# A change to a kernel

A Trainium2 kernel in Tile for eight cores. Each change is traced through the code before it is run; then its result is given, and at the end why.

## The inputs

From the reference program:

~~~python
D_MODEL = 2048
BATCH = 1
SEQ = 256
DEPTH = 1
PLE_DIM = 256
R_HEADS = 16
R_HEAD = 64
R_WIDTH = R_HEADS * R_HEAD
DECAY_LORA = 64
AAA_LORA = 64
GATE_LORA = 160
R_GN_EPS = 64e-5
RWKV_COLS = 3 * R_WIDTH + DECAY_LORA + AAA_LORA + GATE_LORA
M_HEADS = 8
M_QK = 64
M_V = 128
M_WIDTH = M_HEADS * M_V
CONV_K = 4
CHUNK = 128
M_NORM_EPS = 1e-6
MLSTM_COLS = 2 * M_HEADS * M_QK + 2 * M_WIDTH + 2 * M_HEADS
GATE_COLS = 2 * D_MODEL
IN_COLS = RWKV_COLS + MLSTM_COLS + GATE_COLS
N_GROUPS = 4
EXPERTS_PER_GROUP = 8
N_EXPERTS = N_GROUPS * EXPERTS_PER_GROUP
TOP_K = 2
D_EXPERT = 512
MOE_BLOCK = 128
LN_EPS = 1e-5
ALPHA = (2 * DEPTH) ** 0.25
BETA = (8 * DEPTH) ** -0.25
kernel_name = 'hybrid_rwkv7_mlstm_hmoe_block'
F32 = jnp.float32
~~~

The reference program's inputs, by name, type and shape, before any split over the cores:

~~~text
x: bfloat16 [1, 256, 2048]
p: bfloat16 [1, 1, 256, 256]
w_in: bfloat16 [1, 2048, 10544]
mu_shift: bfloat16 [1, 3360]
w0: bfloat16 [1, 1024]
w_w2: bfloat16 [1, 64, 1024]
a0: bfloat16 [1, 1024]
w_a2: bfloat16 [1, 64, 1024]
w_g2: bfloat16 [1, 160, 1024]
k_k: bfloat16 [1, 1024]
k_a: bfloat16 [1, 1024]
r_k: bfloat16 [1, 16, 64]
lnx_w: bfloat16 [1, 1024]
lnx_b: bfloat16 [1, 1024]
conv_w: bfloat16 [1, 4, 1024]
conv_b: bfloat16 [1, 1024]
i_bias: bfloat16 [1, 8]
f_bias: bfloat16 [1, 8]
mh_w: bfloat16 [1, 1024]
b_gate: bfloat16 [1, 4096]
w_br: bfloat16 [1, 1024, 2048]
w_bm: bfloat16 [1, 1024, 2048]
w_out: bfloat16 [1, 2048, 2048]
ln1_w: bfloat16 [1, 2048]
ln1_b: bfloat16 [1, 2048]
w_rg: bfloat16 [1, 2048, 4]
b_rg: bfloat16 [1, 4]
w_re: bfloat16 [1, 2048, 32]
b_re: bfloat16 [1, 32]
w_gate: bfloat16 [1, 32, 2048, 512]
w_up: bfloat16 [1, 32, 2048, 512]
w_down: bfloat16 [1, 32, 512, 2048]
w_pg: bfloat16 [1, 2048, 2048]
w_ple: bfloat16 [1, 256, 2048]
ln2_w: bfloat16 [1, 2048]
ln2_b: bfloat16 [1, 2048]
~~~

## The kernel

This version passes the check below. Parts that the changes do not touch are left out, as marked.

~~~python
import math
import contextlib
import concourse.bass as bass
import concourse.tile as tile
from concourse import mybir
F32 = mybir.dt.float32
BF = mybir.dt.bfloat16
U8 = mybir.dt.uint8
I32 = mybir.dt.int32
ACT = mybir.ActivationFunctionType
ALU = mybir.AluOpType
AX = ("core_a", "core_b", "hbm")
RG = [list(range(8))]
ALPHA = 2.0 ** 0.25
CDEC = 0.5 * math.exp(-0.5)
CAP = 64
NR = 17
def input_shard_spec():
    return {
        "w_w2": (None, None, AX), "w_a2": (None, None, AX), "w_g2": (None, None, AX),
        "w0": (None, AX), "a0": (None, AX), "k_k": (None, AX), "k_a": (None, AX),
        "lnx_w": (None, AX), "lnx_b": (None, AX), "r_k": (None, AX, None),
        "i_bias": (None, AX), "f_bias": (None, AX), "mh_w": (None, AX),
        "w_br": (None, None, AX), "w_bm": (None, None, AX), "w_out": (None, None, AX),
        "w_pg": (None, None, AX), "w_ple": (None, None, AX),
        "w_gate": (None, AX, None, None), "w_up": (None, AX, None, None),
        "w_down": (None, AX, None, None),
    }
def kernel(tc, ins, outs):
    nc = tc.nc
    V, S, G, PE, SY = nc.vector, nc.scalar, nc.gpsimd, nc.tensor, nc.sync
    ds = bass.ds
    pid = SY.partition_id()
    pid_g = G.partition_id()
    pid_v = V.partition_id()
    es = contextlib.ExitStack()
    with es:
        P = es.enter_context(tc.sbuf_pool(name="pers", bufs=1))
        RW = es.enter_context(tc.sbuf_pool(name="ring", bufs=11))
        PS = es.enter_context(tc.psum_pool(name="ps", bufs=4))
        QS = es.enter_context(tc.psum_pool(name="qs", bufs=2))
        GS = es.enter_context(tc.psum_pool(name="gs", bufs=2))
        esA = contextlib.ExitStack()
        W = esA.enter_context(tc.sbuf_pool(name="stage1", bufs=1))
        W2 = esA.enter_context(tc.sbuf_pool(name="stage1r", bufs=2))
        _n = [0]
        def ps(shape, dt=F32, pool=None):
            _n[0] += 1
            if pool is not None:
                return pool.tile(shape, dt, tag="q", name=f"ps{_n[0]}")
            return PS.tile(shape, dt, tag="ps", name=f"ps{_n[0]}")
        def sb(shape, dt, name, pool=P, tag=None):
            if tag:
                return pool.tile(shape, dt, name=name, tag=tag)
            return pool.tile(shape, dt, name=name)
        moe_ring = [None, 0]
        def ring(n=4096):
            _n[0] += 1
            if moe_ring[0] is not None:
                c = moe_ring[1]
                moe_ring[1] += 1
                if c in (10, 11, 22, 23):
                    return moe_ring[0].tile([128, n], BF, tag="w2", name=f"rw{_n[0]}")
            return RW.tile([128, n], BF, tag="w", name=f"rw{_n[0]}")
        def tt(out, a, b, op, eng=V):
            return eng.tensor_tensor(out=out, in0=a, in1=b, op=op)
        def ts(out, a, s1, s2, o0, o1=None, eng=V):
            if o1 is None:
                return eng.tensor_scalar(out=out, in0=a, scalar1=s1, scalar2=None, op0=o0)
            return eng.tensor_scalar(out=out, in0=a, scalar1=s1, scalar2=s2, op0=o0, op1=o1)
        def stt(out, a, s, b, o0, o1):
            return V.scalar_tensor_tensor(out=out, in0=a, scalar=s, in1=b, op0=o0, op1=o1)
        def act(out, in_, func, bias=None, scale=None):
            kw = {}
            if bias is not None:
                kw["bias"] = bias
            if scale is not None:
                kw["scale"] = scale
            return S.activation(out=out, in_=in_, func=func, **kw)
        def mm(out, lhsT, rhs, start, stop):
            PE.matmul(out, lhsT, rhs, start=start, stop=stop)
        nhalf = sb([128, 4], F32, "nhalf")
        V.memset(nhalf[:], -0.5)
        def rsqrt(name, out, x, n, eps, op=ALU.add, pool=None):
            xe = sb([128, n], F32, name + "xe", pool or W)
            ts(xe[:], x, eps, None, op)
            return tt(out, xe[:], nhalf[:, 0:n], ALU.pow, G)
# ... lines 88 to 90 left out
        idn = sb([128, 128], BF, "idn")
# ... lines 92 to 102 left out
        S.dma_start(out=prow[3:5, :], in_=ins["mu_shift"][0, 3072:3328].rearrange("(a b) -> a b", a=2))
        S.dma_start(out=prow[0:3, :], in_=ins["mu_shift"][0, 0:3072].rearrange("(a b) -> a b", a=3)[:, ds(S.partition_id() * 128, 128)])
        S.dma_start(out=wwa[0:64, :], in_=ins["w_w2"][0])
        S.dma_start(out=wwa[64:128, :], in_=ins["w_a2"][0])
# ... lines 107 to 124 left out
        def rowb(name, src, n):
            t = sb([128, n], BF, name)
            G.dma_start(out=t[:], in_=src.partition_broadcast(128))
            return t
# ... lines 129 to 131 left out
        def wcols(dst, col, n, q=4):
            for j in range(0, 16, q):
                SY.dma_start(out=dst[:, j:j + q, :], in_=w_in[0, j * 128:(j + q) * 128, ds(col, n)].rearrange("(j p) c -> p j c", p=128))
        LW = 288
# ... lines 136 to 196 left out
        V.tensor_copy(out=iot2[:], in_=io_t[:])
        V.tensor_copy(out=ios[:], in_=io_s[:])
        idf = sb([128, 128], F32, "idf")
        V.tensor_copy(out=idf[:], in_=idn[:])
# ... lines 201 to 211 left out
        V.tensor_copy(out=xr[:], in_=xr_i[:])
# ... lines 213 to 218 left out
        V.tensor_copy(out=cmask[:, 1, :], in_=gtm[:])
# ... lines 220 to 229 left out
        V.tensor_copy(out=MM0[:].rearrange("p c h t -> p (c h) t"), in_=idn[:].unsqueeze(1).to_broadcast([128, 4, 128]))
        V.tensor_copy(out=MT0[:].rearrange("p c h t -> p (c h) t"), in_=idn[:].unsqueeze(1).to_broadcast([128, 4, 128]))
        ET = sb([128, 2, 3, 2, 128], BF, "ET", W)
        T3 = sb([128, 2, 3, 2, 128], BF, "T3", W)
        KR = sb([128, 2, 2, 2, 128], BF, "KR", W)
# ... lines 235 to 237 left out
        def busy(n, after):
            p = ps([128, 512], pool=QS)
            with tc.issue_after(after.ins):
                for _ in range(n):
                    mm(p[:], idn[:], wpl[:].rearrange("p a b -> p (a b)"), True, True)
        def proj(w, c0, n, pool=None, after=None):
            if after is not None:
                with tc.issue_after(after.ins):
                    return proj(w, c0, n, pool)
            p = ps([n, 256], pool=pool)
            for j in range(16):
                wj = w[j // 8][:, j % 8, c0:c0 + n] if isinstance(w, list) else w[:, j, c0:c0 + n]
                last_mm[0] = PE.matmul(p[:], wj, xT[:, j, :], start=j == 0, stop=j == 15)
            return p
        def shift(name, p, mu, om_, n, odt=F32):
            rot = name in ("wa", "g1", "g2")
            zp = sb([n, 257], F32, name + "zp", W2, tag="zp")
            V.memset(zp[:, 0:1], 0.0)
            act(zp[:, 1:257], p, ACT.Copy, scale=mu)
            z = sb([n, 256], odt, name + "z", W2 if rot else W, tag="zt" if rot else None)
            stt(z[:], p, om_, zp[:, 0:256], ALU.mult, ALU.add)
            return z
        def shifti(name, p, i, odt=F32):
            return shift(name, p[:], cols[:, i:i + 1], omu[:, i:i + 1], 128, odt)
# ... lines 262 to 266 left out
        V.tensor_copy(out=cols[:], in_=pcol[:])
# ... lines 268 to 285 left out
        V.tensor_copy(out=wain[64:128, :], in_=zwa[64:128, :])
# ... lines 287 to 289 left out
            xc = sb([128, 2, 256], F32, "xc", tag="xc")
# ... lines 291 to 303 left out
        V.tensor_copy(out=rnx[:], in_=rnt[:].unsqueeze(2).to_broadcast([128, 4, 64]))
        Q = sb([128, 257], F32, "Q", W)
        V.memset(Q[:, 0:1], 0.0)
        V.tensor_tensor_scan(out=Q[:, 1:257], data0=th[:], data1=ones[:], initial=0.0, op0=ALU.add, op1=ALU.add)
# ... lines 308 to 328 left out
        def c2(a):
            return a.rearrange("p (c t) -> p c t", c=2)
        LT = [sb([128, 2, 128], BF, f"LT{c}", W) for c in range(2)]
# ... lines 332 to 348 left out
        MM = [MM0[:, c] for c in range(2)]
        MT = [MT0[:, c] for c in range(2)]
# ... lines 351 to 419 left out
        S.copy(out=vT[:], in_=p[:])
        BK = sb([128, 2, 128], BF, "BK", W)
# ... lines 422 to 424 left out
        S.copy(out=BK[:], in_=p[:])
# ... lines 426 to 445 left out
        V.tensor_copy(out=bon[:], in_=p[:])
# ... lines 447 to 451 left out
        for c in range(2):
# ... lines 453 to 463 left out
            U = sb([128, 2, 64], BF, f"U{c}", W)
# ... lines 465 to 501 left out
        lf = ea
        stt(lf[:], zf[:], 0.0, ea[:], ALU.min, ALU.subtract)
        Fc = sb([1, 256], F32, "Fc", W)
        V.tensor_tensor_scan(out=Fc[:], data0=ones[0:1, :], data1=lf[:], initial=0.0, op0=ALU.mult, op1=ALU.add)
        rows = sb([1, 3, 256], F32, "rows", W)
        tt(rows[:, 0, :], irow[:], Fc[:], ALU.subtract)
        V.tensor_tensor_scan(out=rows[:, 1, :], data0=ones[0:1, :], data1=rows[:, 0, :], initial=-3.0e38, op0=ALU.mult, op1=ALU.max)
        tt(rows[:, 2, :], Fc[:], rows[:, 1, :], ALU.add)
        pqk = proj(wqk, 0, 128, GS)
        zc = sb([128, 259], F32, "zc", W, tag="t_t2")
        V.memset(zc[:, 0:3], 0.0)
# ... lines 513 to 519 left out
        ct = sb([128, 256], F32, "ct", W, tag="t_rnx")
        act(ct[:], ca[:], ACT.Tanh, scale=0.5)
        stt(ct[:], ct[:], 1.0, ca[:], ALU.add, ALU.mult)
        mq = sb([64, 256], BF, "mq", W)
        mk_ = sb([64, 256], BF, "mk_", W)
        act(mq[:], ct[0:64, :], ACT.Copy, scale=0.5)
        act(mk_[:], ct[64:128, :], ACT.Copy, scale=0.0625)
        pg = ps([128, 2, 128], pool=QS)
        for t in range(2):
            mm(pg[:, t, :], sg1[:, t * 128:(t + 1) * 128], wgg[:, 0, :], True, False)
            mm(pg[:, t, :], sg2[:, t * 128:(t + 1) * 128], wgg[0:32, 1, :], False, True)
        lwg = sb([128, 2, 128], F32, "lwg", W)
        bvg = sb([128, 2, 128], F32, "bvg", W)
        tt(lwg[:], pg[:], lnxw[:].unsqueeze(1).to_broadcast([128, 2, 128]), ALU.mult)
        tt(bvg[:], pg[:], bvf, ALU.mult)
        yTr = [sb([128, 128], BF, f"yTr{t}") for t in range(2)]
        for t in range(2):
# ... lines 537 to 547 left out
            for h in range(2):
                stt(yn[:, h, :], yp[:, h, :], mv[:, h, 0:1], lw_h[:, h, :], ALU.subtract, ALU.mult)
            yb = sb([128, 2, 64], BF, f"yb{t}", W)
            for h in range(2):
                stt(yb[:, h, :], yn[:, h, :], rs[:, h:h + 1], bv_h[:, h, :], ALU.mult, ALU.add)
            p = ps([128, 128], BF)
            PE.transpose(p[:], yb[:].rearrange("p a b -> p (a b)"), idn[:])
            S.copy(out=yTr[t][:], in_=p[:])
        yall = sb([128, 4096], BF, "yall", tag="B")
        yma = yall[:, 0:2048].rearrange("p (r t) -> p r t", r=8)
# ... lines 558 to 562 left out
        def bcast(i, every, mine, **kw):
            n = cc.remote_dma_broadcast_einops(every, mine, remote_sem=cc.sems[i], **kw)
            sent = nc.cur_bb.bb.instructions[-1]
            cc.wait_inc(cc.sems[i], n, acquire=[every])
            return sent
# ... lines 568 to 574 left out
        for t in range(2):
            p = ps([128, 256], pool=GS)
            for j in range(16):
                last_vo = PE.matmul(p[:], xT[:, j, t * 128:(t + 1) * 128], wvo[:, j, :, :].rearrange("p a b -> p (a b)"), start=j == 0, stop=j == 15)
            act(om[:, t, :], p[:, 128:256], ACT.Tanh, scale=0.5)
            V.tensor_copy(out=Vm[:, t, 0:128], in_=p[:, 0:128])
        for t in range(2):
            stt(om[:, t, :], om[:, t, :], 1.0, mhh[:], ALU.add, ALU.mult)
        pM = ps([128, 256], pool=QS)
        pc = ps([128, 2, 2], pool=QS)
# ... lines 585 to 590 left out
        V.tensor_copy(out=gcol[:, 0, :], in_=pc[:, 0, :])
        act(gcol[:, 1, :], pc[:, 1, :], ACT.Exp, scale=-1.0)
        ts(gcol[:, 1, :], gcol[:, 1, :], 1e18, None, ALU.min)
        exs = []
        for s_, t0_, n in ((0, 0, 256), (1, 128, 128)):
            ex = sb([128, n], F32, f"ex{s_}", W, tag="t_av" if s_ == 0 else "t_io3")
            act(ex[:], pM[:, t0_:t0_ + n], ACT.Exp, bias=gcol[:, 0, s_:s_ + 1], scale=-1.0)
            G.affine_select(out=ex[:, 0:128], in_=ex[:, 0:128], pattern=[[1, 128]], compare_op=ALU.is_ge, fill=0.0, base=0, channel_multiplier=-1)
            exs.append(ex)
        ST = sb([128, 3, 128], BF, "ST", W)
# ... lines 601 to 614 left out
        for t in range(2):
            st = sb([128, 6], F32, f"mst{t}", W)
            V.bn_stats(out=st[:], in_=pn_[:, t, 0:128])
            V.bn_aggr(out=mv[:, t, :], in_=st[:])
        stt(den[:, 0, :], den[:, 1, :], 1e-6, mv[:, :, 1], ALU.mult, ALU.add)
        with tc.issue_after(sent_y):
            rsqrt("rm", den[:, 1, :], den[:, 0, :], 2, 1e-37, ALU.max)
        hm = sb([128, 2, 128], F32, "hm", W)
        yb = sb([128, 2, 128], BF, "ymb", W)
        for t in range(2):
            stt(hm[:, t, :], pn_[:, t, 0:128], mv[:, t, 0:1], om[:, t, :], ALU.subtract, ALU.mult)
        for t in range(2):
            ts(yb[:, t, :], hm[:, t, :], den[:, 1, t:t + 1], None, ALU.mult)
        p = ps([128, 2, 128], BF, pool=QS)
        for t in range(2):
            ym_t = PE.transpose(p[:, t, :], yb[:, t, :], idn[:])
        S.copy(out=yTm[:], in_=p[:].rearrange("p a b -> p (a b)"))
        gt = sb([128, 2, 2, 256], F32, "gt", tag="gt")
        for q in (1, 0):
            for j in range(2):
                p = proj(wg[q], 128 * j, 128, GS, None if q else ym_t)
                act(gt[:, q, j, :], p[:], ACT.Tanh, bias=hb[:, 2 * q + j:2 * q + j + 1], scale=0.5)
        sent_ym = bcast(0, yma, yTm[:], repeat="R p t -> S p R t")
        esA.close()
        moe_ring[0] = es.enter_context(tc.sbuf_pool(name="ring2", bufs=2, reuse_waits="tile"))
        W = es.enter_context(tc.sbuf_pool(name="stage2", bufs=1, reuse_waits="tile"))
# ... lines 641 to 643 left out
        for t in range(2):
            p = ps([128, 2, 128])
            for j in range(2):
                for c in range(8):
                    with tc.issue_after(ym_t.ins):
                        mm(p[:, j, :], wb[:, 0, c, 128 * j:128 * j + 128], yra[t][:, c, :], c == 0, c == 7)
            stt(u1[:, t], gt[:, 0, :, t * 128:(t + 1) * 128], 1.0, p[:], ALU.add, ALU.mult)
        for t in range(2):
            p = ps([128, 2, 128])
            for j in range(2):
                for c in range(8):
                    last_mix = PE.matmul(p[:, j, :], wb[:, 1, c, 128 * j:128 * j + 128], yma[:, c, t * 128:(t + 1) * 128], start=c == 0, stop=c == 7)
            stt(u2[:, t], gt[:, 1, :, t * 128:(t + 1) * 128], 1.0, p[:], ALU.add, ALU.mult)
            last_mt = tt(mixT[t][:], u1[:, t], u2[:, t], ALU.add)
            bcast(3 + t, mal[:, t], mixT[t][:], repeat="R p a t -> S p R a t")
        x1m = [sb([128, 134], F32, f"x1m{t}", W) for t in range(2)]
        for t in range(2):
# ... lines 661 to 664 left out
            xq = x1m[t][:, 0:128].bitcast(BF)
            stt(xq, p[:], 0.5, xc[:, t, :], ALU.mult, ALU.add)
            V.bn_stats(out=x1m[t][:, 128:134], in_=xq)
            bcast(5 + t, x1a[:, t], x1m[t][:], repeat="R p f -> S p R f")
# ... lines 669 to 678 left out
        for d, s in ((wrs, wrt), (brs, brt)):
            for o, n, c in ((0, 4, 0), (4, 8, og * 8 + 4), (12, 4, pid_g * 4 + 4), (16, 1, og)):
                G.tensor_copy(out=d[..., o:o + n], in_=s[..., ds(c, n)])
        p = ps([128, 32], BF, pool=QS)
        PE.transpose(p[:], lrow[:], idn[0:32, 0:32])
        l1 = sb([128, 2, 16], F32, "l1")
        V.tensor_copy(out=l1[:].rearrange("p a b -> p (a b)"), in_=p[:])
        l1b = sb([128, 16, 2], BF, "l1b")
        V.tensor_copy(out=l1b[:].rearrange("p j a -> p a j"), in_=p[:].rearrange("p (a j) -> p a j", a=2))
        onb = sb([128, 128], BF, "onb")
        V.memset(onb[:], 1.0)
        wrb = sb([128, 16, NR], BF, "wrb", W)
        tt(wrb[:], wrs[:], l1[:, 1, :].unsqueeze(2).to_broadcast([128, 16, NR]), ALU.mult)
        tt(wrs[:], wrs[:], l1[:, 0, :].unsqueeze(2).to_broadcast([128, 16, NR]), ALU.mult)
        prc = ps([128, 2, NR], pool=QS)
        for q, w_ in ((0, wrb), (1, wrs)):
# ... lines 695 to 708 left out
        with tc.issue_after(last_mt.ins):
            for j in range(16):
                ts(wpg[:, j, :], wpg[:, j, :], l1[:, 0, j:j + 1], None, ALU.mult)
        ppT = sb([128, 2, 256], BF, "ppT", W, tag="y20")
        p = ps([128, 2, 2, 128], BF, pool=QS)
        for j in range(2):
            for t in range(2):
                with tc.issue_after(last_mix.ins):
                    PE.transpose(p[:, j, t, :], pp[:, t, 128 * j:128 * j + 128], idn[:])
        act(ppT[:].rearrange("p a b -> p (a b)"), p[:].rearrange("p a t b -> p (a t b)"), ACT.Copy, scale=0.5)
        busy(4, last_mix)
        pls2 = sb([128, 2, 256], BF, "pls2", W)
        p = ps([128, 2, 256], pool=QS)
        for a in range(2):
            for j in range(2):
                with tc.issue_after(last_wo.ins):
                    last_pl = PE.matmul(p[:, a, :], wpl[:, j, a * 128:(a + 1) * 128], ppT[:, j, :], start=j == 0, stop=j == 1)
        S.copy(out=pls2[:], in_=p[:])
        busy(5, last_pl)
        xh = sb([128, 2, 2048], BF, "xh", W, tag="xh")
        x1T = sb([128, 16, 256], BF, "x1T", W, tag="x1T")
        OH = sb([128, 2, 4, CAP], BF, "OH", W)
        OHw = sb([128, 2, 4, CAP], BF, "OHw", W)
        OHT = sb([128, 2, 256], BF, "OHT", W)
        own = sb([128, 2, 4], F32, "own", W)
        mo = sb([128, 2, 4], BF, "mo", W)
        mv = sb([128, 2, 2], F32, "l1mv", W)
# ... lines 736 to 740 left out
        rk = sb([128, 2, 4], F32, "rk", W)
        pple = [ps([128, 256], pool=GS) for _ in range(2)]
        def ple(t, a):
            for j in range(16):
                mm(pple[a][:, t * 128:(t + 1) * 128], wpg[:, j, a * 128:(a + 1) * 128], x1T[:, j, t * 128:(t + 1) * 128], j == 0, j == 15)
        prt = ps([128, 2, NR], pool=QS)
        prk = ps([128, 2, 4], pool=QS)
        for t in range(2):
# ... lines 749 to 752 left out
            for q in range(4):
                p = ps([128, 4, 128], BF)
                for j in range(4):
                    PE.transpose(p[:, j, :], x1a[:, t, 2 * q + j // 2, (j % 2) * 64:(j % 2) * 64 + 64].bitcast(BF), idn[:])
                last_cp = (V.tensor_copy if q % 2 else S.copy)(out=x1T[:, 4 * q:4 * q + 4, t * 128:(t + 1) * 128], in_=p[:])
            for j in range(16):
                last_rt = PE.matmul(prt[:, t, :], x1T[:, j, t * 128:(t + 1) * 128], wrs[:, j, :], start=j == 0, stop=j == 15)
            with tc.issue_after(last_rt.ins):
                ple(0, t)
            with tc.issue_after(last_cp.ins):
                ts(xh[:, t, :].rearrange("p (a b) -> p a b", a=8), x1a[:, t, :, 0:128].bitcast(BF), mv[:, t, 0:1], l1r[:, t:t + 1], ALU.subtract, ALU.mult)
            stt(lg[:, t, :], rcc[:, 1, :], mv[:, t, 0:1], prt[:, t, :], ALU.mult, ALU.add)
            stt(lg[:, t, :], lg[:, t, :], l1r[:, t:t + 1], rcc[:, 0, :], ALU.mult, ALU.add)
            V.tensor_reduce(out=gm[:, t:t + 1], in_=lg[:, t, 0:4], axis=mybir.AxisListType.X, op=ALU.max)
            V.max(out=t8[:, t, :], in_=lg[:, t, 4:12])
            tt(gsel[:, t:t + 1], lg[:, t, 16:17], gm[:, t:t + 1], ALU.is_ge)
            last_mo = stt(mo[:, t, :], lg[:, t, 12:16], t8[:, t, 1:2], gsel[:, t:t + 1].to_broadcast([128, 4]), ALU.is_ge, ALU.mult)
            ts(rk[:, t], mo[:, t], -4096.0, 4096.0, ALU.mult, ALU.add)
        for t in range(2):
# ... lines 772 to 775 left out
        for t in range(2):
            with tc.issue_after(last_mo.ins):
                tt(rk[:, t], rk[:, t], prk[:, t], ALU.add)
                tt(OH[:, t], iot2[:, 0:CAP].unsqueeze(1).to_broadcast([128, 4, CAP]), rk[:, t].unsqueeze(2).to_broadcast([128, 4, CAP]), ALU.is_equal)
        with tc.issue_after(prk_mm.ins):
            ple(1, 0)
        lw1 = sb([128, 2, 2, 256], BF, "lw1", W)
        lw2 = sb([128, 2, 2, 256], BF, "lw2", W)
        with tc.issue_after(pow_l.ins):
            for dst, names in ((lw1, ("ln1_w", "ln1_b")), (lw2, ("ln2_w", "ln2_b"))):
                for q, nm in enumerate(names):
                    for g in range(4):
                        G.dma_start(out=dst[32 * g:32 * g + 32, q], in_=ins[nm][0, :].rearrange("(d g c) -> g d c", d=2, g=4)[g].partition_broadcast(32))
        XsT = sb([128, 16, 4 * CAP], BF, "XsT", tag="C")
        for j2 in range(8):
            p = ps([128, 2, 4 * CAP])
            for a in range(2):
                j = 2 * j2 + a
                for t in range(2):
                    last_g = PE.matmul(p[:, a, :], xh[:, t, j * 128:(j + 1) * 128], OH[:, t].rearrange("p a b -> p (a b)"), start=t == 0, stop=t == 1)
            for a in range(2):
                j = 2 * j2 + a
                if j2 % 2:
                    last_xs = ts(XsT[:, j, :], p[:, a, :], l1[:, 0, j:j + 1], l1[:, 1, j:j + 1], ALU.mult, ALU.add)
                else:
                    act(XsT[:, j, :], p[:, a, :], ACT.Identity, bias=l1[:, 1, j:j + 1], scale=l1[:, 0, j:j + 1])
        with tc.issue_after(last_g.ins):
            ple(1, 1)
        sgs = [sb([128, 256], F32, f"sg{a}", W, tag=f"sg{a}") for a in range(2)]
        for a in range(2):
            S.copy(out=sgs[a][:], in_=pple[a][:])
        late = contextlib.ExitStack()
        late.enter_context(tc.issue_after(last_xs.ins))
        pcn = ps([1, 4], pool=QS)
        for t in range(2):
            mm(pcn[:], onb[:, 0:1], mo[:, t, :], t == 0, t == 1)
        cnt = sb([1, 12], F32, "cnt", W)
        flg = sb([1, 1], I32, "flg", W)
        stt(cnt[:, 0:4], pcn[:], CAP + 0.5, bits[:], ALU.is_gt, ALU.mult)
        ts(cnt[:, 4:8], pcn[:], 128.5, 16.0, ALU.is_gt, ALU.mult)
        tt(cnt[:, 0:4], cnt[:, 0:4], cnt[:, 4:8], ALU.add)
        V.tensor_reduce(out=cnt[:, 8:9], in_=cnt[:, 0:4], axis=mybir.AxisListType.X, op=ALU.add)
        V.tensor_copy(out=flg[:], in_=cnt[:, 8:9])
        c4 = sb([128, 2, 8], F32, "c4", W)
        ge = sb([128, 2, 4], F32, "ge", W)
        tt(ge[:], lg[:, :, 0:4], gm[:].unsqueeze(2).to_broadcast([128, 2, 4]), ALU.subtract)
        act(ge[:], ge[:], ACT.Exp)
        el = sb([128, 2, 5], F32, "el", W)
        tt(el[:, :, 0:4], lg[:, :, 12:16], t8[:, :, 0:1].to_broadcast([128, 2, 4]), ALU.subtract)
        tt(el[:, :, 4:5], t8[:, :, 1:2], t8[:, :, 0:1], ALU.subtract)
        act(el[:], el[:], ACT.Exp)
        V.tensor_reduce(out=c4[:, :, 0:1], in_=ge[:], axis=mybir.AxisListType.X, op=ALU.add)
        stt(c4[:, :, 1:2], el[:, :, 4:5], 1.0, c4[:, :, 0:1], ALU.add, ALU.mult)
        ts(c4[:, :, 1:2], c4[:, :, 1:2], 2.0, None, ALU.mult)
        V.reciprocal(out=c4[:, :, 2:3], in_=c4[:, :, 1:2])
        tt(own[:], el[:, :, 0:4], c4[:, :, 2:3].to_broadcast([128, 2, 4]), ALU.mult)
        for t in range(2):
            tt(OHw[:, t], OH[:, t], own[:, t, :].unsqueeze(2).to_broadcast([128, 4, CAP]), ALU.mult)
        late.close()
        def onehots():
            for pr in range(2):
                p = ps([128, 2, 128], BF, pool=QS)
                for t in range(2):
                    PE.transpose(p[:, t, :], OHw[:, t, 2 * pr:2 * pr + 2, :].rearrange("p a b -> p (a b)"), idn[:])
                S.copy(out=OHT[:, pr, :], in_=p[:].rearrange("p a b -> p (a b)"))
        ET_ = mybir.EngineType
        CE = (ET_.PE, ET_.Activation, ET_.DVE)
        def onehot(dst, e, s0, n):
            for t in range(2):
                tt(dst[:, t, :], iot2[:, s0:s0 + n], rk[:, t, e:e + 1].to_broadcast([128, n]), ALU.is_equal)
        H2 = sb([128, 4, 4, 64], BF, "H2o", W)
        ho = sb([128, 2, 256], BF, "ho", W)
        OH2T = sb([128, 4, 256], BF, "OH2T", W)
        povf = sb([128, 2, 8, 256], BF, "povf", W)
        with tc.issue_after(sent_ym):
            G.memset(povf[:].rearrange("p a b c -> p (a b c)"), 0.0)
        def swish(h_, gate, up, w):
            th_ = sb([128, 512], F32, "tho", W, tag="xo")
            act(th_[:, 0:w], gate, ACT.Tanh, scale=0.5)
            stt(th_[:, 0:w], th_[:, 0:w], 1.0, gate, ALU.add, ALU.mult)
            tt(h_, th_[:, 0:w], up, ALU.mult)
        def flip(dst, h_, n):
            p = ps([128, 4, n], BF, pool=QS)
            for f in range(4):
                PE.transpose(p[:, f, :], h_[:, f * 128:(f + 1) * 128], idn[0:n, 0:n])
            S.copy(out=dst, in_=p[:])
        def weighted(oh, e, dst, n):
            for t in range(2):
                tt(oh[:, t, :], oh[:, t, :], own[:, t, e:e + 1].to_broadcast([128, n]), ALU.mult)
            p = ps([128, 256], pool=GS)
            for r0 in range(0, 128, n):
                for t in range(2):
                    mm(p[r0:r0 + n, t * 128:(t + 1) * 128], oh[:, t, :], idn[:], True, True)
            V.tensor_copy(out=dst, in_=p[:])
        def over(e, wts):
            xo = sb([128, 16, 64], BF, f"xo{e}", W, tag="xo")
            for h in range(2):
                p = ps([128, 8, 64], pool=QS)
                for jj in range(8):
                    j = 8 * h + jj
                    for t in range(2):
                        mm(p[:, jj, :], xh[:, t, j * 128:(j + 1) * 128], oh4[:, t, e, :], t == 0, t == 1)
                if h:
                    for jj in range(8):
                        j = 8 + jj
                        act(xo[:, j, :], p[:, jj, :], ACT.Identity, bias=l1[:, 1, j:j + 1], scale=l1[:, 0, j:j + 1])
                else:
                    tt(xo[:, 0:8, :], p[:], l1[:, 0, 0:8].unsqueeze(2).to_broadcast([128, 8, 64]), ALU.mult)
                    tt(xo[:, 0:8, :], xo[:, 0:8, :], l1[:, 1, 0:8].unsqueeze(2).to_broadcast([128, 8, 64]), ALU.add)
            pg = [ps([128, 256], pool=GS) for _ in range(2)]
            for q in range(2):
                for j in range(16):
                    for h in range(2):
                        mm(pg[q][64 * h:64 * h + 64, :], xo[:, j, :], wts[q][j // 8][:, j % 8, 256 * h:256 * h + 256], j == 0, j == 15)
            swish(ho[:, e % 2, :], pg[0][:], pg[1][:], 256)
        def over_down(e, dh, wd):
            if dh == 0:
                p = ps([128, 2, 2, 64], BF, pool=QS)
                for b in range(2):
                    PE.transpose(p[:, b].rearrange("p a s -> p (a s)"), ho[:, e % 2, b * 128:(b + 1) * 128], idn[:])
                S.copy(out=H2[:, e].rearrange("p (a b) s -> p a b s", a=2), in_=p[:].rearrange("p b a s -> p a b s"))
            y2 = sb([128, 512], BF, f"y2{e}{dh}", W, tag=f"y2{dh}")
            py = ps([128, 512], pool=QS)
            for f in range(4):
                for n in range(2):
                    mm(py[64 * n:64 * n + 64, :], H2[:, e, f, :], wd[:, f, n * 512:(n + 1) * 512], f == 0, f == 3)
            V.tensor_copy(out=y2[:, 0:256], in_=py[:, 0:256])
            S.copy(out=y2[:, 256:512], in_=py[:, 256:512])
            for i2 in (0, 2, 1, 3):
                hs = slice(64 * (i2 // 2), 64 * (i2 // 2) + 64)
                p = ps([128, 2, 256], pool=GS if i2 % 2 else QS)
                o = povf[:, dh, 2 * i2:2 * i2 + 2, :]
                for a in range(2):
                    i = 2 * (i2 % 2) + a
                    if i2 % 2:
                        mm(p[:, a, :], idn[:], o[:, a, :], True, False)
                    mm(p[:, a, :], y2[hs, i * 128:(i + 1) * 128], OH2T[hs, e, :], i2 % 2 == 0, True)
                if i2 % 2:
                    S.copy(out=o, in_=p[:])
                else:
                    tt(o, p[:], o, ALU.add)
        pall = sb([128, 2, 8, 8, 32], BF, "pall", tag="A")
        fin = sb([128, 8, 2, 256], BF, "fin", tag="B")
        plea = sb([128, 8, 2, 32], BF, "plea")
        blk2 = contextlib.ExitStack()
        cc = blk2.enter_context(tc.collective(replica_groups=RG, sems=5, shared_outs=[pall[:], fin[:], plea[:]]))
        H = [sb([128, 4, CAP], BF, f"H{e}", W) for e in range(4)]
        oh4 = sb([128, 2, 4, 64], BF, "oh4", W)
        for t in range(2):
            with tc.issue_after(last_xs.ins):
                tt(oh4[:, t], iot2[:, 64:128].unsqueeze(1).to_broadcast([128, 4, 64]), rk[:, t].unsqueeze(2).to_broadcast([128, 4, 64]), ALU.is_equal)
        def over_onehots():
            ohw4 = sb([128, 2, 4, 64], BF, "ohw4", W, tag="own2")
            for t in range(2):
                tt(ohw4[:, t], oh4[:, t], own[:, t, :].unsqueeze(2).to_broadcast([128, 4, 64]), ALU.mult)
            for e in range(4):
                p = ps([128, 256], pool=GS)
                for r0 in (0, 64):
                    for t in range(2):
                        with tc.issue_after(last_gu[0].ins):
                            mm(p[r0:r0 + 64, t * 128:(t + 1) * 128], ohw4[:, t, e, :], idn[:], True, True)
                S.copy(out=OH2T[:, e, :], in_=p[:])
        def load_gu(e, nm):
            res = []
            for h in range(2):
                r_ = ring()[:].rearrange("p (j c) -> p j c", c=512)
                for j in range(8):
                    SY.dma_start(out=r_[:, j, :], in_=ins[nm][0, e, (8 * h + j) * 128:(8 * h + j + 1) * 128, :])
                res.append(r_)
            return res
        def swiglu(dst, pg, name, n):
            th_ = sb([128, 4, n], F32, name, W, tag=name)
            act(th_[:], pg[:, 0], ACT.Tanh, scale=0.5)
            stt(th_[:], th_[:], 1.0, pg[:, 0], ALU.add, ALU.mult)
            return tt(dst, th_[:], pg[:, 1], ALU.mult)
        last_gu = [None]
        last_sw = [last_xs]
        regs = []
        def gate_up(e):
            wts = [load_gu(e, "w_gate"), load_gu(e, "w_up")]
            def run(dst, x, name):
                pg = ps([128, 2, 4, CAP])
                with tc.issue_after(last_sw[0].ins):
                    for q in range(2):
                        for f in range(4):
                            for j in range(16):
                                last_gu[0] = PE.matmul(pg[:, q, f, :], wts[q][j // 8][:, j % 8, f * 128:(f + 1) * 128], x(j), start=j == 0, stop=j == 15)
                last_sw[0] = swiglu(dst, pg, name, CAP)
            run(H[e][:], lambda j: XsT[:, j, e * CAP:(e + 1) * CAP], "sth")
            if e == 0:
                with tc.issue_after(last_gu[0].ins):
                    regs.append(nc.values_load(flg[0:1, 0:1], engines=CE, min_val=0, max_val=79))
            with tc.issue_after(last_sw[0].ins), tc.If((regs[0] & (1 << e)) > 0):
                over(e, wts)
            if e == 0:
                with tc.issue_after(last_gu[0].ins):
                    regs.append(nc.values_load(flg[0:1, 0:1], engines=CE + (ET_.Pool,), min_val=0, max_val=79))
        Y = sb([128, 2, 2048], BF, "Y", W, tag="x1T")
        def load_down(e, dh):
            r_ = ring()[:].rearrange("p (f c) -> p f c", c=1024)
            for n in range(2):
                for f in range(4):
                    SY.dma_start(out=r_[:, f, n * 512:(n + 1) * 512], in_=ins["w_down"][0, e, f * 128:(f + 1) * 128, dh * 1024 + n * 512:dh * 1024 + (n + 1) * 512])
            return r_
        def loads(pr, dh):
            return [load_down(2 * pr + i, dh) for i in range(2)]
        def down(pr, dh, wd):
            for n in range(2):
                py = ps([128, 512])
                for f in range(4):
                    for i in range(2):
                        mm(py[64 * i:64 * i + 64, :], H[2 * pr + i][:, f, :], wd[i][:, f, n * 512:(n + 1) * 512], f == 0, f == 3)
                (V.tensor_copy if n else S.copy)(out=Y[:, pr, dh * 1024 + n * 512:dh * 1024 + (n + 1) * 512], in_=py[:])
        def down_over(pr, dhs, wds):
            with tc.If((regs[0] & (3 << 2 * pr)) > 0):
                for i in range(2):
                    with tc.If((regs[0] & (1 << 2 * pr + i)) > 0):
                        for dh in dhs:
                            over_down(2 * pr + i, dh, wds[dh][i])
        def rest():
            n = 128
            xo = [sb([128, 8, n], BF, f"xo3{h}", W, tag=f"u{h + 1}") for h in range(2)]
            w3 = sb([128, 4, 512], BF, "w3", tag="gt")[:]
            for e in range(4):
                oh = sb([128, 2, n], BF, f"oh3{e}", W, tag="mixT0")
                onehot(oh, e, 128, n)
                for j0 in range(0, 16, 4):
                    p = ps([128, 4, n], pool=QS)
                    for jj in range(4):
                        j = j0 + jj
                        for t in range(2):
                            mm(p[:, jj, :], xh[:, t, j * 128:(j + 1) * 128], oh[:, t, :], t == 0, t == 1)
                    for jj in range(4):
                        j = j0 + jj
                        act(xo[j // 8][:, j % 8, :], p[:, jj, :], ACT.Identity, bias=l1[:, 1, j:j + 1], scale=l1[:, 0, j:j + 1])
                pg = [ps([128, 512], pool=QS) for _ in range(2)]
                for q, nm in enumerate(("w_gate", "w_up")):
                    for j0 in range(0, 16, 4):
                        G.dma_start(out=w3, in_=ins[nm][0, e, j0 * 128:(j0 + 4) * 128, :].rearrange("(j p) c -> p j c", p=128))
                        for j in range(4):
                            mm(pg[q][:], xo[(j0 + j) // 8][:, (j0 + j) % 8, :], w3[:, j, :], j0 + j == 0, j0 + j == 15)
                h_ = sb([128, 512], BF, f"h3{e}", W, tag="y20")
                swish(h_[:], pg[0][:], pg[1][:], 512)
                H3 = sb([128, 4, n], BF, f"H3{e}", W, tag="y21")
                flip(H3[:], h_, n)
                OH3T = sb([128, 256], BF, f"OH3T{e}", W, tag="mixT1")
                weighted(oh, e, OH3T[:], n)
                for dh in range(2):
                    for q in range(2):
                        G.dma_start(out=w3, in_=ins["w_down"][0, e, :, dh * 1024 + q * 512:dh * 1024 + (q + 1) * 512].rearrange("(f p) c -> p f c", p=128))
                        py = ps([128, 512], pool=QS)
                        for f in range(4):
                            mm(py[:], H3[:, f, :], w3[:, f, :], f == 0, f == 3)
                        y3 = sb([128, 512], BF, f"y3{e}{dh}{q}", W, tag="oh3y")
                        S.copy(out=y3[:], in_=py[:])
                        for i2 in range(2):
                            p = ps([128, 2, 256], pool=QS)
                            for a in range(2):
                                i = 2 * i2 + a
                                mm(p[:, a, :], y3[:, i * 128:(i + 1) * 128], OH3T[:], True, True)
                            o = povf[:, dh, 4 * q + 2 * i2:4 * q + 2 * i2 + 2, :]
                            tt(o, p[:], o, ALU.add)
        gate_up(0)
        gate_up(1)
        with tc.issue_after(last_sw[0].ins):
            onehots()
            over_onehots()
        plem = sb([128, 8, 2, 32], BF, "plem", W)
        mrx = sb([128, 2, 2, 128], F32, "mrx", W, tag="u1")
        mrb = sb([128, 2, 256], F32, "mrb", W, tag="u2")
        p = ps([128, 2, 256], pool=QS)
        for t in range(2):
            with tc.issue_after(last_xs.ins):
                V.tensor_copy(out=mrx[:, 0, t, :], in_=mv[:, t, 0:1].to_broadcast([128, 128]))
                V.tensor_copy(out=mrx[:, 1, t, :], in_=l1r[:, t:t + 1].to_broadcast([128, 128]))
        for q in range(2):
            for t in range(2):
                mm(p[:, q, t * 128:(t + 1) * 128], mrx[:, q, t, :], idf[:], True, True)
        S.copy(out=mrb[:], in_=p[:])
        for a in range(2):
            sg = sgs[a]
            stt(sg[:], mrb[:, 0, :], pgb[:, a, 0:1], sg[:], ALU.mult, ALU.add)
            tt(sg[:], sg[:], mrb[:, 1, :], ALU.mult)
            act(sg[:], sg[:], ACT.Tanh, bias=pgb[:, a, 1:2], scale=0.5)
            stt(plem[:, :, a, :], sg[:].rearrange("p (s t) -> p s t", s=8), 1.0, pls2[:, a].rearrange("p (s t) -> p s t", s=8), ALU.add, ALU.mult)
        bcast(0, plea[:], plem[:], rearrange="R p S a t -> S p R a t")
        own2 = sb([128, 2, 256], BF, "own2", W, tag="own2")
        with tc.issue_after(last_xs.ins):
            V.memset(own2[:], 0.0)
        for t in range(2):
            V.tensor_copy(out=own2[:, t, t * 128:(t + 1) * 128], in_=idn[:])
        sel = sb([128, 2, 32], BF, "sel", W)
        V.tensor_copy(out=sel[:], in_=own2[:, :, ds(pid_v * 32, 32)])
        base = sb([128, 512], F32, "base", tag="xc")
        p = ps([128, 512], pool=QS)
        for dh in range(2):
            for g in range(4):
                c = (dh * 4 + g) * 256
                for t in range(2):
                    mm(p[32 * g:32 * g + 32, dh * 256:dh * 256 + 256], sel[:, t, :], xh[:, t, c:c + 256], t == 0, t == 1)
        stt(base[:], p[:], ALPHA, lw1[:, 0].rearrange("p a b -> p (a b)"), ALU.mult, ALU.mult)
        stt(base[:], lw1[:, 1].rearrange("p a b -> p (a b)"), ALPHA, base[:], ALU.mult, ALU.add)
        wd = [loads(0, dh) for dh in range(2)]
        for dh in range(2):
            down(0, dh, wd[dh])
        down_over(0, (0, 1), wd)
        gate_up(2)
        with tc.If(regs[1] > 15):
            rest()
        gate_up(3)
        part = sb([128, 2, 8, 8, 32], BF, "part", W, tag="xh")
        pT = [ps([128, 256], pool=QS) for _ in range(2)]
        acc = sb([128, 512], F32, "acc", W)
        st2 = sb([128, 2, 6], F32, "st2", W)
        wd = [loads(1, dh) for dh in range(2)]
        for dh in range(2):
            down(1, dh, wd[dh])
            down_over(1, (dh,), wd)
            for i2 in range(4):
                pc_ = ps([128, 2, 256])
                for a in range(2):
                    i = 8 * dh + 2 * i2 + a
                    mm(pc_[:, a, :], idn[:], povf[:, dh, 2 * i2 + a, :], True, False)
                    for pr in range(2):
                        last_c = PE.matmul(pc_[:, a, :], Y[:, pr, i * 128:(i + 1) * 128], OHT[:, pr, :], start=False, stop=pr == 1)
                o = part[:, dh, :, 2 * i2:2 * i2 + 2, :]
                (V.tensor_copy if i2 % 2 else S.copy)(out=o, in_=pc_[:].rearrange("p a (s t) -> p s a t", s=8))
            bcast(1 + dh, pall[:, dh], part[:, dh], rearrange="R p S a t -> S p R a t")
        for dh in range(2):
            for a in range(2):
                for r in range(9):
                    with tc.issue_after(last_c.ins):
                        for g in range(4):
                            i = 2 * g + a
                            if r == 0:
                                src = plea[:, 4 * dh + g, a, :]
                            else:
                                src = pall[:, dh, r - 1, i, :]
                            mm(pT[dh][32 * g:32 * g + 32, a * 128:a * 128 + 128], src, idn[:], r == 0, r == 8)
            sl = slice(dh * 256, dh * 256 + 256)
            tt(acc[:, sl], pT[dh][:], base[:, sl], ALU.add)
            V.bn_stats(out=st2[:, dh, :], in_=acc[:, sl])
        mg = sb([128, 4], F32, "mg", W)
        V.bn_aggr(out=mg[:, 0:2], in_=st2[:].rearrange("p a b -> p (a b)"))
        stt(mg[:, 1:2], mg[:, 0:1], mg[:, 0:1], mg[:, 1:2], ALU.mult, ALU.add)
        grp = sb([128, 4, 32], F32, "grp")
        for g in range(4):
            for q in range(4):
                V.tensor_scalar(out=grp[32 * g:32 * g + 32, q, :], in0=idf[32 * g:32 * g + 32, 32 * g:32 * g + 32], scalar1=0.25, scalar2=None, op0=ALU.mult)
        p = ps([128, 2], pool=QS)
        mm(p[:], grp[:].rearrange("p a b -> p (a b)"), mg[:, 0:2], True, True)
        ms = sb([128, 4], F32, "ms", W)
        V.tensor_copy(out=ms[:, 0:2], in_=p[:])
        stt(ms[:, 2:3], ms[:, 0:1], ms[:, 0:1], ms[:, 1:2], ALU.mult, ALU.subtract)
        ts(ms[:, 2:3], ms[:, 2:3], -1.0, 0.0, ALU.mult, ALU.max)
        rsqrt("l2r", ms[:, 3:4], ms[:, 2:3], 1, 1e-5, pool=W)
        o1 = sb([128, 512], BF, "o1", W, tag="sg0")
        o2 = sb([128, 2, 256], BF, "o2", W, tag="sg1")
        for dh in range(2):
            sl = slice(dh * 256, dh * 256 + 256)
            stt(o1[:, sl], acc[:, sl], ms[:, 0:1], lw2[:, 0, dh, :], ALU.subtract, ALU.mult)
        for dh in range(2):
            sl = slice(dh * 256, dh * 256 + 256)
            stt(o2[:, dh, :], o1[:, sl], ms[:, 3:4], lw2[:, 1, dh, :], ALU.mult, ALU.add)
            bcast(3 + dh, fin[:, :, dh, :], o2[:, dh, :], repeat="R p f -> S p R f")
            for g in range(4):
# ... lines 1142 to 1154 left out
~~~

## The check

Each version is built for the chip and then run in the instruction-level simulator with its race detector on. The run must end, and the outputs must be finite and agree with the reference within bounds. A version can fail by a data race, a semaphore race, a deadlock, NaN or inf, wrong values, a read of memory that it has not written, or a refusal by the build. The simulator fills memory that was never written with NaN and refuses most reads of bytes that still belong to an earlier tile. Tile gives a tile its slot at its first write; tiles of one tag take their slots in the order in which the code first writes them, while other ready work may be reordered; a deadlock over slots is found when the kernel is built.

## Change 1, to the kernel above

~~~diff
--- before.py
+++ after.py
@@ -844,16 +844,16 @@
             for t in range(2):
                 tt(dst[:, t, :], iot2[:, s0:s0 + n], rk[:, t, e:e + 1].to_broadcast([128, n]), ALU.is_equal)
         H2 = sb([128, 4, 4, 64], BF, "H2o", W)
-        ho = sb([128, 2, 256], BF, "ho", W)
-        OH2T = sb([128, 4, 256], BF, "OH2T", W)
+        ho = sb([64, 2, 512], BF, "ho", W)
+        OH2T = sb([128, 2, 256], BF, "OH2T", W)
         povf = sb([128, 2, 8, 256], BF, "povf", W)
         with tc.issue_after(sent_ym):
             G.memset(povf[:].rearrange("p a b c -> p (a b c)"), 0.0)
-        def swish(h_, gate, up, w):
-            th_ = sb([128, 512], F32, "tho", W, tag="xo")
-            act(th_[:, 0:w], gate, ACT.Tanh, scale=0.5)
-            stt(th_[:, 0:w], th_[:, 0:w], 1.0, gate, ALU.add, ALU.mult)
-            tt(h_, th_[:, 0:w], up, ALU.mult)
+        def swish(h_, gate, up, n):
+            th_ = sb([128, 512], F32, "tho", W, tag="xo")[0:n, :]
+            act(th_, gate, ACT.Tanh, scale=0.5)
+            stt(th_, th_, 1.0, gate, ALU.add, ALU.mult)
+            tt(h_, th_, up, ALU.mult)
         def flip(dst, h_, n):
             p = ps([128, 4, n], BF, pool=QS)
             for f in range(4):
@@ -880,20 +880,19 @@
                         j = 8 + jj
                         act(xo[:, j, :], p[:, jj, :], ACT.Identity, bias=l1[:, 1, j:j + 1], scale=l1[:, 0, j:j + 1])
                 else:
-                    tt(xo[:, 0:8, :], p[:], l1[:, 0, 0:8].unsqueeze(2).to_broadcast([128, 8, 64]), ALU.mult)
-                    tt(xo[:, 0:8, :], xo[:, 0:8, :], l1[:, 1, 0:8].unsqueeze(2).to_broadcast([128, 8, 64]), ALU.add)
-            pg = [ps([128, 256], pool=GS) for _ in range(2)]
-            for q in range(2):
-                for j in range(16):
-                    for h in range(2):
-                        mm(pg[q][64 * h:64 * h + 64, :], xo[:, j, :], wts[q][j // 8][:, j % 8, 256 * h:256 * h + 256], j == 0, j == 15)
-            swish(ho[:, e % 2, :], pg[0][:], pg[1][:], 256)
+                    for j in (0, 4):
+                        o = xo[:, j:j + 4, :]
+                        tt(o, p[:, j:j + 4], l1[:, 0, j:j + 4].unsqueeze(2).to_broadcast([128, 4, 64]), ALU.mult)
+                        tt(o, o, l1[:, 1, j:j + 4].unsqueeze(2).to_broadcast([128, 4, 64]), ALU.add)
+            pg = ps([128, 512], pool=QS)
+            for j in range(16):
+                for q in range(2):
+                    mm(pg[64 * q:64 * q + 64, :], xo[:, j, :], wts[q][j // 8][:, j % 8, :], j == 0, j == 15)
+            swish(ho[:, e % 2, :], pg[0:64, :], pg[64:128, :], 64)
         def over_down(e, dh, wd):
             if dh == 0:
-                p = ps([128, 2, 2, 64], BF, pool=QS)
-                for b in range(2):
-                    PE.transpose(p[:, b].rearrange("p a s -> p (a s)"), ho[:, e % 2, b * 128:(b + 1) * 128], idn[:])
-                S.copy(out=H2[:, e].rearrange("p (a b) s -> p a b s", a=2), in_=p[:].rearrange("p b a s -> p a b s"))
+                flip(H2[:, e], ho[:, e % 2, :], 64)
+                weighted(oh4[:, :, e, :], e, OH2T[:, e % 2, :], 64)
             y2 = sb([128, 512], BF, f"y2{e}{dh}", W, tag=f"y2{dh}")
             py = ps([128, 512], pool=QS)
             for f in range(4):
@@ -909,7 +908,7 @@
                     i = 2 * (i2 % 2) + a
                     if i2 % 2:
                         mm(p[:, a, :], idn[:], o[:, a, :], True, False)
-                    mm(p[:, a, :], y2[hs, i * 128:(i + 1) * 128], OH2T[hs, e, :], i2 % 2 == 0, True)
+                    mm(p[:, a, :], y2[hs, i * 128:(i + 1) * 128], OH2T[hs, e % 2, :], i2 % 2 == 0, True)
                 if i2 % 2:
                     S.copy(out=o, in_=p[:])
                 else:
@@ -924,17 +923,6 @@
         for t in range(2):
             with tc.issue_after(last_xs.ins):
                 tt(oh4[:, t], iot2[:, 64:128].unsqueeze(1).to_broadcast([128, 4, 64]), rk[:, t].unsqueeze(2).to_broadcast([128, 4, 64]), ALU.is_equal)
-        def over_onehots():
-            ohw4 = sb([128, 2, 4, 64], BF, "ohw4", W, tag="own2")
-            for t in range(2):
-                tt(ohw4[:, t], oh4[:, t], own[:, t, :].unsqueeze(2).to_broadcast([128, 4, 64]), ALU.mult)
-            for e in range(4):
-                p = ps([128, 256], pool=GS)
-                for r0 in (0, 64):
-                    for t in range(2):
-                        with tc.issue_after(last_gu[0].ins):
-                            mm(p[r0:r0 + 64, t * 128:(t + 1) * 128], ohw4[:, t, e, :], idn[:], True, True)
-                S.copy(out=OH2T[:, e, :], in_=p[:])
         def load_gu(e, nm):
             res = []
             for h in range(2):
@@ -1015,7 +1003,7 @@
                         for j in range(4):
                             mm(pg[q][:], xo[(j0 + j) // 8][:, (j0 + j) % 8, :], w3[:, j, :], j0 + j == 0, j0 + j == 15)
                 h_ = sb([128, 512], BF, f"h3{e}", W, tag="y20")
-                swish(h_[:], pg[0][:], pg[1][:], 512)
+                swish(h_[:], pg[0][:], pg[1][:], n)
                 H3 = sb([128, 4, n], BF, f"H3{e}", W, tag="y21")
                 flip(H3[:], h_, n)
                 OH3T = sb([128, 256], BF, f"OH3T{e}", W, tag="mixT1")
@@ -1039,7 +1027,11 @@
         gate_up(1)
         with tc.issue_after(last_sw[0].ins):
             onehots()
-            over_onehots()
+        wd = [loads(0, dh) for dh in range(2)]
+        for dh in range(2):
+            down(0, dh, wd[dh])
+        down_over(0, (0, 1), wd)
+        gate_up(2)
         plem = sb([128, 8, 2, 32], BF, "plem", W)
         mrx = sb([128, 2, 2, 128], F32, "mrx", W, tag="u1")
         mrb = sb([128, 2, 256], F32, "mrb", W, tag="u2")
@@ -1075,11 +1067,6 @@
                     mm(p[32 * g:32 * g + 32, dh * 256:dh * 256 + 256], sel[:, t, :], xh[:, t, c:c + 256], t == 0, t == 1)
         stt(base[:], p[:], ALPHA, lw1[:, 0].rearrange("p a b -> p (a b)"), ALU.mult, ALU.mult)
         stt(base[:], lw1[:, 1].rearrange("p a b -> p (a b)"), ALPHA, base[:], ALU.mult, ALU.add)
-        wd = [loads(0, dh) for dh in range(2)]
-        for dh in range(2):
-            down(0, dh, wd[dh])
-        down_over(0, (0, 1), wd)
-        gate_up(2)
         with tc.If(regs[1] > 15):
             rest()
         gate_up(3)
~~~

### Trace

1. The hunks, in order.
 - `ho` goes from [128,2,256] to [64,2,512] BF, and `OH2T` from four expert slots to two. `swish` takes a partition count `n`; its `th_` (tag "xo") becomes `[0:n, :]`.
 - `over`: the bias step runs in two pieces of four columns. One QS tile `pg` [128,512] replaces two GS tiles: gate in rows 0-63, up in rows 64-127.
 - `over_down`: `flip` builds `H2` and `weighted` builds `OH2T[:, e % 2]`, both at `dh == 0`.
 - The read becomes `OH2T[hs, e % 2, :]`.
 - `over_onehots` goes, with `ohw4` (tag "own2").
 - `rest` passes `n` to `swish`.
 - The first pair's loads, `down(0)`, `down_over(0)` and `gate_up(2)` move ahead of the `plem`/`base` block; the call of `over_onehots` goes.

2. Space. `ho`: 2*512*2 = 2048 B per partition, was 1024. `OH2T`: 2*256*2 = 1024 B, was 2048. The sum is unchanged. Tag "own2" keeps `own2`, 2*256*2 = 1024 B, the size `ohw4` also had (2*4*64*2). Tag "xo" holds 2048 B for either tile.

3. The new `pg`. 512 F32 is 2 KiB, one bank. For j=0, `mm(pg[64 * q:64 * q + 64, :], xo[:, j, :], wts[q][j // 8][:, j % 8, :], j == 0, j == 15)` has lhsT [128,64], rhs [128,512] and output [64,512]. Do the two interleaved groups clear each other's bits? With q=0 the output is quadrants 0 and 1; with q=1, quadrants 2 and 3. The Trainium skill's PSUM page says a start flag clears the bank only on the quadrants written, and groups in different quadrants are independent. Order is q=0 start, q=1 start, then j=1..14 without a flag, then j=15 with stop. Both sums are intact. K is 128 in both, so they are column tiles and not different row tiles.

4. QS slots in `over`: two `p` tiles, then `pg`, with two slots. `pg` needs the first `p` evacuated, which the `tt` calls do without needing `pg`. `swish` releases `pg`. No slot awaited here is held by a tile that needs the waiting one to be released, so there is no cycle.

5. The bias step. j=0: `o = xo[:, 0:4, :]`, input `p[:, 0:4]` of a [128,8,64] tile, broadcast `l1[:, 0, 0:4]` to [128,4,64]. j=4 covers columns 4-7; the `h` branch covers 8-15. All 16 columns are written before the matmuls read them, and the values match those of the one-piece form.

6. `swish` at n=64. `act(th_, gate, ...)` writes SBUF rows 0-63 from PSUM rows 0-63, [64,512] each. `stt` reads `th_` and `gate`, both at 0. `tt(h_, th_, up, ALU.mult)` reads SBUF start 0 and PSUM start 64 and writes `ho` start 0. Is the mixed start legal? One tensor input is in PSUM, within the limit of one. The refusal NCC_IBIR297, as the Trainium skill's VectorE page states it, compares the starts of SBUF inputs, and the hang condition needs two SBUF tensor inputs. Here each instruction has one SBUF input. The hold model tracks start quadrants per memory, so a PSUM input at quadrant 2 only delays an instruction. Neither rule catches it; a stricter simulator check is not excluded by the printed lines.

7. Does `th_` overwrite `xo` too early (one tag, one slot)? Its first write reads `gate`, complete only after j=15 has read `xo[:, 15, :]`. `up` is complete then as well, or is waited on by the `tt`. Rows 64-127 of `th_` stay unwritten, and no line reads them at n=64. In `rest`, n=128 gives all rows, width 512, as its `pg` and `h_` have.

8. `flip(H2[:, e], ho[:, e % 2, :], 64)`. `h_` is [64,512]; each f takes [64,128] with `idn[0:64, 0:64]` to `p[:, f, :]` [128,64] BF, matching dtypes. The paired 2-byte slots have even length 64 and start at multiples of 128 B. The copy fills `H2[:, e]` as [128,4,64]; `over_down` reads `H2[:, e, f, :]` as feature block f. Row s of `ho` is now token slot s, and column f*128+k is feature f*128+k, so block f holds the right features. The old special rearrangement goes together with the layout it served.

9. `weighted(oh4[:, :, e, :], e, OH2T[:, e % 2, :], 64)`. `oh[:, t, :]` is [128,64]. It scales `oh4` in place by `own`. Is the unweighted `oh4` still needed? `over(e)` is its gatherer and runs in `gate_up(e)`: `gate_up(0)` and `gate_up(1)` precede `down_over(0)`; `gate_up(2)` and `gate_up(3)` precede `down_over(1)`. Scaling expert 0 leaves the columns of expert 2 alone. Is anything scaled twice? Only at `dh == 0`, once per expert.

10. `OH2T` contents. `weighted` runs r0 = 0 and 64, t = 0 and 1, so rows 0-127 and columns 0-255 of `p` are all written, each by a start/stop matmul, none accumulating. Both `hs` halves are therefore defined. Conditions: pr=0 goes e=0 dh 0,1, then e=1 dh 0,1. pr=1 goes e=2 dh0, e=3 dh0, then e=2 dh1, e=3 dh1 under the same `regs[0]` bits. Slots 0 and 1 hold experts 2 and 3 through the second call, so no write comes between. An expert whose branch is skipped is not read either.

11. `ho` reuse. Slot 0 is written by `over(0)`, read in `down_over(0)` at dh 0, then rewritten by `over(2)`. `gate_up(2)` still follows `down_over(0)` in the new order. Slot 1 is alike for experts 1 and 3.

12. Engines in the branches: `flip` and `weighted` use PE, Scalar and Vector, which `CE` covers. The GS tile in `weighted` is freed by `V.tensor_copy` before the later GS writes need both slots; `pple` was already copied into `sgs`, so it holds neither.

13. The move. Ring calls, counted from 0: `gate_up(0)` 0-3, `gate_up(1)` 4-7, loads 8-11, `gate_up(2)` 12-15, `gate_up(3)` 16-19, last loads 20-23. This order is unchanged, so counts 10, 11, 22 and 23 still go to `ring2` for down weights.

14. Tags across the move. `Y` (tag "x1T") is now written before the `plem` block; that block reads `sgs`, `mrb`, `pgb` and `pls2`, not `x1T`. `base` reads `xh`, whose tag `part` takes only after `gate_up(3)`. `mrx` and `mrb` (tags "u1", "u2") still precede the `xo3` tiles in `rest`. `lw1` and `sel` are unaffected.

15. Could the later `bcast(0, plea[:], ...)` hang the cores? Each core now sends after the code of `gate_up(2)`, whose branch uses only `CE` engines and local data. The send still precedes `If(regs[1] > 15)`, the branch with Pool DMAs, on every core. The only read of `plea` is the final `r == 0` matmul. Semaphore 0 has the same single broadcast and wait, so no count changes.

16. Removed block: `over_onehots` wrote `OH2T` and carried an `issue_after(last_gu[0].ins)`, an ordering edge only. Its writer is replaced by step 9; data dependencies cover the reads. Lines 1142 to 1154 are left out, but the diff does not touch them.

17. Weighing. Shapes, slots, accumulation bits and first writes all close. The riskiest new access is `tt(h_, th_, up, ALU.mult)` with `up` at PSUM partition 64; it closes because the start-partition rule is on SBUF inputs and this instruction has one. Next is the in-place scaling of `oh4`, closed by `over(e, wts)` coming before each `over_down`. The forecast is a pass.

Verdict before the run: it passes the check (chance of passing: 87 in 100).

### Result

The version passed the check.

## Why change 1 passed

A near version deadlocked:

~~~text
concourse.bass_interp.DeadlockException: Deadlock detected!
Tile OH2T3_3941 (needed by I-3928, BassTileConditionalBlock from kernel.py::981) is waiting for a slot of tag 'OH2T' of pool 'stage2' (bufs=1); all of that tag's slots are held by OH2T2_3887.
If the tiles on a line above must be live at the same time, raise bufs= for their tag or give some of them another tag.
Core 0 deadlocked waiting for tile slot OH2T3_3941 (space=SB, bytes=65536, tag=Some("OH2T_stage2_1145")) in instruction I-3928
~~~

From that version to this one (the hunks that bear on the fault; 2 others are left out):

~~~diff
--- before.py
+++ after.py
@@ -846,5 +846,5 @@
         H2 = sb([128, 4, 4, 64], BF, "H2o", W)
         ho = sb([64, 2, 512], BF, "ho", W)
-        OH2T = {}
+        OH2T = sb([128, 2, 256], BF, "OH2T", W)
         povf = sb([128, 2, 8, 256], BF, "povf", W)
         with tc.issue_after(sent_ym):
@@ -893,6 +893,5 @@
             if dh == 0:
                 flip(H2[:, e], ho[:, e % 2, :], 64)
-                OH2T[e] = sb([128, 256], BF, f"OH2T{e}", W, tag="OH2T")
-                weighted(oh4[:, :, e, :], e, OH2T[e][:], 64)
+                weighted(oh4[:, :, e, :], e, OH2T[:, e % 2, :], 64)
             y2 = sb([128, 512], BF, f"y2{e}{dh}", W, tag=f"y2{dh}")
             py = ps([128, 512], pool=QS)
@@ -910,5 +909,5 @@
                     if i2 % 2:
                         mm(p[:, a, :], idn[:], o[:, a, :], True, False)
-                    mm(p[:, a, :], y2[hs, i * 128:(i + 1) * 128], OH2T[e][hs, :], i2 % 2 == 0, True)
+                    mm(p[:, a, :], y2[hs, i * 128:(i + 1) * 128], OH2T[hs, e % 2, :], i2 % 2 == 0, True)
                 if i2 % 2:
                     S.copy(out=o, in_=p[:])
~~~

The place most likely to break is the life of `OH2T` across the four blocks of the second pair. `down_over(1, (dh,), wd)` is called once per `dh`. At `dh == 0` experts 2 and 3 both write their one-hots, and at `dh == 1` both are read again, so two must be live at once.

The passing version keeps them in one tile, `OH2T = sb([128, 2, 256], BF, "OH2T", W)`, indexed by `e % 2`. Expert 2 uses half 0 and expert 3 half 1. Nothing rewrites either between the two calls, and no new tile has to claim a slot.

The near version made `OH2T[e] = sb([128, 256], BF, f"OH2T{e}", W, tag="OH2T")` in a pool with `bufs=1`. Its message says `OH2T3_3941` waits for a slot of tag `OH2T` that is held by `OH2T2_3887`. Expert 2's tile cannot be released before its read at `dh == 1`, which the code writes after expert 3's first write. That circle is the deadlock. The deciding rule, that tiles live together need separate slots, is in the message. The first pair escapes it: `down_over(0, (0, 1), wd)` finishes both halves of expert 0 before expert 1.

Two other hunks of the near diff are not printed; the message names only tiles of tag `OH2T`.

The trace in hindsight. The forecast was right. Step 10 decided it: it orders e=2 dh0, e=3 dh0, e=2 dh1, e=3 dh1 and finds both halves live across the calls. Step 11 does the same for `ho`, and step 9 clears the in-place scaling of `oh4`.

Step 2's byte counts recompute: `ho` 2048 from 1024, `OH2T` 1024 from 2048. Step 13's ring counts, 0 to 23, hold too.

Two reasons are loose. Step 6 counts one SBUF input in each instruction; the activation has none, since `gate` is in PSUM. In step 7 the wait of the `tt` cannot protect `xo`, because `th_` has been written by then, and the q=1 matmul of j=15 reads `xo` after the q=0 one; what protects it is that Tile releases `xo` only after all its accessors. Step 6 left open whether a stricter check rejects the SBUF input at partition 0 with the PSUM input at 64. The build accepted it; the line lies inside a `tc.If`, nothing printed shows that the simulator took that branch, and the chip was not run. Step 16 touches left-out lines without resting on them.

To carry over. When per-expert tiles replace a shared buffer under one tag, list the order of writes and last reads over every call of the loop, and compare the number live at once with `bufs`; here the second pair needs two.
